# A change to a kernel

A Trainium2 kernel in Tile. Each change is traced through the code before it is run; then its result is given, and at the end why.

## The inputs

From the reference program:

~~~python
D_MODEL = 2048
BATCH = 1
SEQ = 512
DEPTH = 1
GRID_W = 64
N_MIXERS = 2
N_NA_LAYERS = (DEPTH + N_MIXERS - 1) // N_MIXERS
N_MLA_LAYERS = DEPTH // N_MIXERS
RMS_EPS = 1e-6
NA_HEADS = 16
NA_HEAD_DIM = 128
NA_WIDTH = NA_HEADS * NA_HEAD_DIM
NA_KH_MAX = 8
NA_KW = 16
MLA_HEADS = 16
Q_LORA_RANK = 512
KV_LORA_RANK = 512
QK_NOPE_DIM = 128
QK_ROPE_DIM = 64
QK_HEAD_DIM = QK_NOPE_DIM + QK_ROPE_DIM
V_HEAD_DIM = 128
MLA_WIDTH = MLA_HEADS * V_HEAD_DIM
MLA_IN_DIM = Q_LORA_RANK + KV_LORA_RANK + QK_ROPE_DIM + MLA_WIDTH
ROPE_THETA = 10000.0
Q_BLOCK = 128
kernel_name = "hybrid_na_mla_sandwich_encoder"
_drawn_inputs = setup_inputs
def setup_inputs(seed: int = 0) -> dict:
    key = jax.random.key(seed)
    ks = jax.random.split(key, 13)
    def w(k, shape, fan_in):
        return jax.random.normal(k, shape, jnp.float32) * fan_in ** -0.5
    def gain(k, shape):
        return 1.0 + 0.05 * jax.random.normal(k, shape, jnp.float32)
    return {
        "x": jax.random.normal(ks[0], (BATCH, SEQ, D_MODEL), jnp.float32),
        "norm_pre": gain(ks[1], (DEPTH, D_MODEL)),
        "norm_post": gain(ks[2], (DEPTH, D_MODEL)),
        "na_w_in": w(ks[3], (N_NA_LAYERS, D_MODEL, 4 * NA_WIDTH), D_MODEL),
        "na_rpb": 0.1 * jax.random.normal(ks[4], (N_NA_LAYERS, NA_HEADS, 2 * NA_KH_MAX - 1, 2 * NA_KW - 1), jnp.float32),
        "na_w_out": w(ks[5], (N_NA_LAYERS, NA_WIDTH, D_MODEL), NA_WIDTH),
        "mla_w_in": w(ks[6], (N_MLA_LAYERS, D_MODEL, MLA_IN_DIM), D_MODEL),
        "mla_q_norm": gain(ks[7], (N_MLA_LAYERS, Q_LORA_RANK)),
        "mla_w_q_b": w(ks[8], (N_MLA_LAYERS, Q_LORA_RANK, MLA_HEADS * QK_HEAD_DIM), Q_LORA_RANK),
        "mla_kv_norm": gain(ks[9], (N_MLA_LAYERS, KV_LORA_RANK)),
        "mla_w_kv_b": w(ks[10], (N_MLA_LAYERS, KV_LORA_RANK, MLA_HEADS * (QK_NOPE_DIM + V_HEAD_DIM)), KV_LORA_RANK),
        "mla_w_out": w(ks[11], (N_MLA_LAYERS, MLA_WIDTH, D_MODEL), MLA_WIDTH),
    }
def setup_inputs(seed=0):
    import zlib
    import numpy as np
    out = dict(_drawn_inputs(seed))
    spreads = {}
    factors = {}
    for name, (base, spread) in spreads.items():
        noise = np.random.default_rng([zlib.crc32(name.encode()), seed]).standard_normal(out[name].shape)
        drawn = base * np.exp(spread * noise) if base else spread * noise
        out[name] = jnp.asarray(drawn.astype(out[name].dtype))
    for name, factor in factors.items():
        out[name] = (out[name] * factor).astype(out[name].dtype)
    return out
~~~

## The kernel

This version passes the check below. Lines that stand in the diff are not repeated here, as marked.

~~~python
from contextlib import ExitStack
import numpy as np
import concourse.bass as bass
import concourse.tile as tile
from concourse import mybir
from concourse._compat import with_exitstack
from concourse.masks import make_identity
F32 = mybir.dt.float32
F32R = mybir.dt.float32r
AF = mybir.ActivationFunctionType
ALU = mybir.AluOpType
P = 128
D = 2048
L = 512
GRID_W = 64
ROWS = L // GRID_W
HEADS = 16
HD = 128
KW = 16
KT = D // P
# ... lines 21 to 189 stand in the diff
                scalar=-3.0e38,
# ... lines 191 to 217 stand in the diff
            (2, 1, 0, o[:, P : 3 * P]),
            (1, 0, 1, o[:, 0 : 2 * P]),
# ... lines 220 to 226 stand in the diff
                if j == 0:
# ... lines 228 to 393 stand in the diff
            lo = min(max(col - KW // 2, 0), GRID_W - KW)
# ... lines 395 to 402 stand in the diff
    x2 = np.asarray(x).reshape(L, D)
# ... lines 404 to 415 stand in the diff
        "x": x2,
# ... lines 417 to 423 stand in the diff
    feeds = {k: np.ascontiguousarray(v) for k, v in feeds.items()}
    nc = bacc.Bacc("TRN2", target_bir_lowering=False, num_devices=1)
    aps = {k: nc.dram_tensor(f"in_{k}", v.shape, mybir.dt.from_np(v.dtype), kind="ExternalInput").ap() for k, v in feeds.items()}
    out = nc.dram_tensor("out", (L, D), F32, kind="ExternalOutput").ap()
    with tile.TileContext(nc) as tc:
        na_block(tc, *(aps[k] for k in ("xT", "x", "gpre", "gpost", "w_in", "w_out", "rpb", "mask")), out)
    r = run_bass_kernel_spmd(nc, [{f"in_{k}": v for k, v in feeds.items()}], core_ids=[0])
    return r.results[0]["out"].reshape(1, L, D)
~~~

## The check

Each version is built for the chip and then run in the instruction-level simulator with its race detector on. The run must end, and the outputs must be finite and agree with the reference within bounds. A version can fail by a data race, a semaphore race, a deadlock, NaN or inf, wrong values, a read of memory that it has not written, or a refusal by the build. The simulator fills memory that was never written with NaN and refuses most reads of bytes that still belong to an earlier tile. Tile gives a tile its slot at its first write; tiles of one tag take their slots in the order in which the code first writes them, while other ready work may be reordered; a deadlock over slots is found when the kernel is built.

## Change 1, to the kernel above

~~~diff
--- before.py
+++ after.py
@@ -21,169 +21,328 @@
 EPS = 1e-6
 SCALE = HD ** -0.5
 NEG = -1.0e30
-CK = 2
 TBL = 48
-NBIG = 26
 WARM = 8
 SHIFT = P // 2
-STEPS = (
-    (("q", 0), ("k", 0), ("z", 0), ("q", 1)),
-    None,
-    (("k", 1), ("z", 1), ("q", 2), ("k", 2)),
-    (("z", 2), ("q", 3), ("k", 3), ("z", 3)),
-)
+NSTEP = HEADS // 2
+NPASS = 7
+KH = KT // 2
+SLOTS = NPASS * KH
+A11, S1, A12, N2, A22, N4, N3 = range(NPASS)
+B11, B12, B21, B22 = range(4)
+NRAW = 4
+AHEAD = 2
 @with_exitstack
 def na_block(ctx: ExitStack, tc: tile.TileContext, xT, x, gpre, gpost, w_in, w_out, rpb, mask, out):
     nc = tc.nc
     PSUM = bass.MemoryType.PSUM
     cp = ctx.enter_context(tc.tile_pool(name="cp", bufs=1))
     wp = ctx.enter_context(tc.tile_pool(name="wp", bufs=3))
-    hp = ctx.enter_context(tc.tile_pool(name="hp", bufs=KT))
-    ap = ctx.enter_context(tc.tile_pool(name="ap", bufs=2))
-    sp = ctx.enter_context(tc.tile_pool(name="sp", bufs=2))
+    ag = ctx.enter_context(tc.tile_pool(name="ag", bufs=1))
+    ap = ctx.enter_context(tc.tile_pool(name="ap", bufs=4))
+    sp = ctx.enter_context(tc.tile_pool(name="sp", bufs=1))
     pm = ctx.enter_context(tc.tile_pool(name="pm", bufs=1, space=PSUM))
-    px = ctx.enter_context(tc.tile_pool(name="px", bufs=1, space=PSUM))
-    def big(name, dt=F32):
-        return ap.tile([P, L], dt, tag="big", name=name, bufs=NBIG)
+    px = ctx.enter_context(tc.tile_pool(name="px", bufs=2, space=PSUM))
+    dp = ctx.enter_context(tc.tile_pool(name="dp", bufs=1, space=bass.MemoryType.DRAM))
+    def small(tag, name, dt=F32):
+        return ap.tile([P, L], dt, tag=tag, name=name)
+    def pair(name):
+        return ap.tile([P, 2, L], F32, tag="c", name=name, bufs=6)
+    halves = {}
+    def pair_half(i):
+        if i % 2 == 0:
+            halves[i] = pair(f"yg{i}")
+        return halves[i - i % 2][:, i % 2, :]
     gcol = cp.tile([P, KT], F32, name="gcol")
     nc.scalar.dma_start(gcol, gpre)
     nc.scalar.preload_act_table_set("exp_and_others")
-    ones = cp.tile([P, P], F32, name="ones")
-    nc.vector.memset(ones, 1.0)
+    ident = cp.tile([P, P], F32, name="ident")
+    make_identity(nc, ident)
     warm = px.tile([P, P], F32, tag="T", name="warm")
     for i in range(WARM):
-        nc.tensor.matmul(warm, ones, ones, start=True, stop=True)
-    def load_bias(h):
-        raw = sp.tile([P, 7 * TBL + 32], F32, tag="braw", name=f"braw{h}", bufs=1)
-        src = bass.AP(rpb.tensor, rpb.offset + h * 15 * TBL, [[1, 16], [TBL, 8], [1, 7 * TBL + 32]])
-        nc.sync.dma_start(raw, src)
-        bm = sp.tile([P, 3, 256], F32, tag="bm", name=f"bm{h}")
-        rev = bass.AP(raw.tensor, raw.offset + 7 * TBL + 31, [raw.ap[0], [-1, 32], [-TBL, 8]])
-        for i in range(3):
-            nc.vector.tensor_tensor(
-                bm[:, i, :].rearrange("p (a b) -> p a b", b=8),
-                rev,
-                mask_sb[:, i, :].rearrange("p (a b) -> p a b", b=8),
-                ALU.add,
-            )
-        return bm
-    def load_w(src, n, name):
-        raw = wp.tile([P, CK, L], F32, tag="raw", name=f"raw_{name}")
-        nc.sync.dma_start(raw[:, :n, :], src)
-        return raw
-    def split_w(raw, n, name):
-        hi = wp.tile([P, CK, L], F32R, tag="hi", name=f"hi_{name}")
-        lo = wp.tile([P, CK, L], F32R, tag="lo", name=f"lo_{name}")
-        nc.scalar.copy(hi[:, :n, :], raw[:, :n, :])
-        nc.vector.tensor_tensor(lo[:, :n, :], raw[:, :n, :], hi[:, :n, :].bitcast(F32), ALU.subtract)
-        return hi, lo
-    def split(src, name, alloc=None):
-        alloc = alloc or (lambda nm: big(nm, F32R))
-        hi, lo = alloc(f"{name}h"), alloc(f"{name}l")
+        nc.tensor.matmul(warm, ident, ident, start=True, stop=True)
+    mhalf = cp.tile([P, 4], F32, name="mhalf")
+    nc.gpsimd.memset(mhalf, -0.5)
+    mask_sb = cp.tile([P, 3, 32], F32, name="mask_sb")
+    edge = {}
+    for i, zero in ((0, slice(0, 64)), (3, slice(192, 256))):
+        edge[i] = cp.tile([P, 256], F32, name=f"edge{i}")
+        nc.gpsimd.memset(edge[i][:, zero], 0.0)
+    rc = cp.tile([P, 4], F32, name="rc")
+    part = cp.tile([P, 4, 4], F32, name="part")
+    ms = cp.tile([P, 4], F32, name="ms")
+    A = {(k, o): ag.tile([P, 2, 256], F32R, tag=f"a{k}_{o}", name=f"a{k}_{o}") for k in range(KH) for o in range(NPASS)}
+    T = [cp.tile([P, L], F32, name=f"t{k}") for k in range(KH)]
+    def load_t(step, q, k):
+        nc.sync.dma_start(T[k], w_in[step, q, k])
+    def add_t(step, q, k):
+        nc.gpsimd.dma_start(T[k], w_in[step, q, k], accum_op=ALU.add)
+    X = {}
+    def load_x(k, half):
+        kk, late = k % KH, k >= KH
+        if k not in X:
+            if late:
+                X[k] = small("v" if kk < 4 else "z", f"x{k}")
+            elif kk < 4:
+                X[k] = small("qk", f"x{k}")
+            else:
+                if kk % 2 == 0:
+                    X["c", kk] = pair(f"x{k}")
+                X[k] = X["c", kk - kk % 2][:, kk % 2, :]
+        hs = slice(256 * half, 256 * half + 256)
+        nc.sync.dma_start(X[k][:, hs], xT[k][:, hs])
+    def scale_x(k, half):
+        t = X[k][:, 256 * half : 256 * half + 256]
+        nc.scalar.activation(t, t, AF.Copy, scale=gcol[:, k : k + 1])
+        return t
+    def split_a(src, k, o):
+        hi, lo = A[k, o][:, 0, :], A[k, o][:, 1, :]
         nc.scalar.copy(hi, src)
         nc.vector.tensor_tensor(lo, src, hi.bitcast(F32), ALU.subtract)
+    def prep_a(o, k):
+        x0, x1 = (X.get(k), X.get(k + KH))
+        h0, h1 = slice(0, 256), slice(256, 512)
+        if o == A11:
+            split_a(scale_x(k, 0), k, o)
+        elif o == S1:
+            a, b = scale_x(k, 1), scale_x(k + KH, 1)
+            s = sp.tile([P, 256], F32, tag=f"p{1 + k % 2}", name=f"s1_{k}")
+            nc.vector.tensor_tensor(s, a, b, ALU.subtract)
+            split_a(s, k, o)
+        elif o == A12:
+            split_a(scale_x(k + KH, 0), k, o)
+            nc.vector.tensor_tensor(x0[:, h1], x0[:, h0], x0[:, h1], ALU.subtract)
+        elif o == N2:
+            nc.vector.tensor_tensor(x0[:, h0], x1[:, h1], x0[:, h1], ALU.add)
+            split_a(x0[:, h0], k, o)
+        elif o == A22:
+            split_a(x1[:, h1], k, o)
+        elif o == N4:
+            nc.vector.tensor_tensor(x0[:, h0], x1[:, h0], x0[:, h0], ALU.subtract)
+            split_a(x0[:, h0], k, o)
+        else:
+            split_a(x0[:, h1], k, o)
+    x_v = x.rearrange("(r c) d -> c r d", c=GRID_W)
+    out_v = out.rearrange("(r c) d -> c r d", c=GRID_W)
+    def square_x(i):
+        j, n = divmod(i, 4)
+        ns = slice(n * L, (n + 1) * L)
+        t = sp.tile([P, L], F32, tag=("bm", "braw")[i % 2], name=f"sq{i}")
+        if j == 0:
+            nc.sync.dma_start(t[0:64, :], x_v[56:64, :, ns])
+            nc.sync.dma_start(t[64:128, :], x_v[0:8, :, ns])
+        else:
+            nc.sync.dma_start(t, x_v[16 * j - 8 : 16 * j + 8, :, ns])
+        return lambda: nc.scalar.activation(t, t, AF.Square, accum_out=part[:, j, n : n + 1])
+    def rstd():
+        nc.vector.reduce_sum(ms, part, axis=mybir.AxisListType.X)
+        nc.vector.tensor_scalar(ms, ms, 1.0 / D, EPS, ALU.mult, ALU.add)
+        nc.gpsimd.tensor_tensor(rc, ms, mhalf, ALU.pow)
+    NIN = NSTEP * SLOTS
+    NOUT = 4 * KT
+    N = NIN + NOUT
+    def where(m):
+        return m // SLOTS, m % SLOTS // KH, m % KH
+    def is_raw(m):
+        return m >= NIN or where(m)[1] in (2, 5)
+    raws, at_prep = {}, {}
+    seq = [m for m in range(N) if is_raw(m)]
+    for i, m in enumerate(seq):
+        e = max(m - 6, seq[i - NRAW] if i >= NRAW else 0)
+        at_prep.setdefault(e, []).append(m)
+    def load_raw(m):
+        raws[m] = wp.tile([P, L], F32, tag="raw", name=f"raw{m}", bufs=NRAW)
+        if m < NIN:
+            step, p, k = where(m)
+            src = w_in[step, B21 if p == 2 else B22, k]
+        else:
+            n, k = divmod(m - NIN, KT)
+            src = w_out[n, k]
+        nc.sync.dma_start(raws[m], src)
+    W = {}
+    def prep(m):
+        if m < NIN:
+            step, p, k = where(m)
+            if step == 0:
+                prep_a(p, k)
+        src = raws.pop(m) if is_raw(m) else T[k]
+        hi = wp.tile([P, L], F32R, tag="hi", name=f"hi{m}")
+        lo = wp.tile([P, L], F32R, tag="lo", name=f"lo{m}")
+        nc.scalar.copy(hi, src)
+        nc.vector.tensor_tensor(lo, src, hi.bitcast(F32), ALU.subtract)
+        W[m] = (hi, lo)
+        if m < NIN:
+            if p == 0:
+                add_t(step, B12, k)
+            elif p == 1:
+                add_t(step, B22, k)
+            elif p == 3:
+                add_t(step, B21, k)
+            elif p == 4:
+                load_t(step, B12, k)
+                add_t(step, B22, k)
+            elif p == 6 and step + 1 < NSTEP:
+                load_t(step + 1, B11, k)
+        for r in at_prep.get(m, ()):
+            load_raw(r)
+    U, C = {}, {}
+    def chain(p):
+        return "XYXYZYZ"[p]
+    def mm_in(m):
+        step, p, k = where(m)
+        c = chain(p)
+        if p in (0, 1, 4) and k == 0:
+            b = (step + (c == "Y")) % 2
+            U[c] = [pm.tile([P, L], F32, tag=f"u{2 * b + s}", name=f"u{step}{c}{s}") for s in range(2)]
+        hi, lo = W.pop(m)
+        a = A[k, p]
+        ops = [(a[:, i, s * P : (s + 1) * P], w, s) for i, w in ((0, hi), (1, hi), (0, lo)) for s in range(2)]
+        if k == KH - 1:
+            ops.sort(key=lambda op: op[2])
+        seen = set()
+        for n, (l, r, s) in enumerate(ops):
+            nc.tensor.matmul(
+                U[c][s],
+                l,
+                r,
+                start=p in (0, 1, 4) and k == 0 and s not in seen,
+                stop=k == KH - 1 and n in (2, 5),
+                skip_group_check=True,
+            )
+            seen.add(s)
+        if k == KH - 1:
+            combine(step, p)
+    def combine(step, p):
+        u = U[chain(p)]
+        c = C.setdefault(step, {})
+        if p == 0:
+            c["12"] = pair(f"s1_{step}")
+            for s in range(2):
+                nc.scalar.copy(c["12"][:, s, :], u[s])
+        elif p == 1:
+            c["21"] = pair(f"s5_{step}")
+            for s in range(2):
+                nc.scalar.copy(c["21"][:, s, :], u[s])
+        elif p == 2:
+            c["11"] = pair(f"c11_{step}")
+            for s in range(2):
+                if step:
+                    nc.scalar.activation(c["11"][:, s, :], u[s], AF.Copy, scale=rc[:, s : s + 1])
+                else:
+                    nc.scalar.copy(c["11"][:, s, :], u[s])
+        elif p == 3:
+            c["22"] = pair(f"e_{step}")
+            for s in range(2):
+                nc.vector.tensor_tensor(c["22"][:, s, :], u[s], c["12"][:, s, :], ALU.subtract)
+            nc.vector.tensor_tensor(c["21"], c["22"], c["21"], ALU.subtract)
+        elif p == 4:
+            for s in range(2):
+                nc.vector.tensor_tensor(c["22"][:, s, :], u[s], c["22"][:, s, :], ALU.add)
+        elif p == 5:
+            for s in range(2):
+                nc.vector.tensor_tensor(c["12"][:, s, :], u[s], c["12"][:, s, :], ALU.subtract)
+            for s in range(2):
+                if step == 0:
+                    scale_c(c["11"], s, 0)
+                scale_c(c["12"], s, 0)
+        else:
+            for s in range(2):
+                nc.vector.tensor_tensor(c["21"][:, s, :], u[s], c["21"][:, s, :], ALU.subtract)
+                nc.vector.tensor_tensor(c["22"][:, s, :], c["22"][:, s, :], u[s], ALU.subtract)
+            for s in range(2):
+                scale_c(c["21"], s, 2)
+            for s in range(2):
+                scale_c(c["22"], s, 2)
+    def scale_c(t, s, j):
+        nc.scalar.activation(t[:, s, :], t[:, s, :], AF.Copy, scale=rc[:, j + s : j + s + 1])
+    T_of, q_of, k_of, z_of, v_of, bm_of, s_of, p_of, pt_of, col_of, g_of = ({} for _ in range(11))
+    graw = dp.tile([HEADS, P, L], F32, name="graw")
+    def split_v(pr, half):
+        src = C[pr][("12", "22")[half]][:, :, 0:256]
+        hi = ap.tile([P, 2, 256], F32R, tag="v", name=f"vh{pr}_{half}")
+        lo = ap.tile([P, 2, 256], F32R, tag="v", name=f"vl{pr}_{half}")
+        nc.scalar.copy(hi, src)
+        nc.vector.tensor_tensor(lo, src, hi.bitcast(F32), ALU.subtract)
+        v_of[pr, half] = (hi, lo)
+    def turn(h, kind):
+        pr, b = divmod(h, 2)
+        cols, at = (("12", "22"), 256 + b * P) if kind == "z" else (("11", "21"), 2 * b * P + (kind == "k") * P)
+        t = px.tile([P, L], F32, tag="T", name=f"t{kind}{h}")
+        for j in range(4):
+            src = C[pr][cols[j // 2]][:, j % 2, at : at + P]
+            if j:
+                dst = t[:, j * P - SHIFT : (j + 1) * P - SHIFT]
+            else:
+                dst = bass.AP(t.tensor, t.offset + L - SHIFT, [t.ap[0], [SHIFT - L, 2], [1, SHIFT]])
+            nc.tensor.transpose(dst, src, ident)
+        T_of[h, kind] = t
+    def split_q(h):
+        t = T_of.pop((h, "q"))
+        hi, lo = small("qk", f"q{h}h", F32R), small("qk", f"q{h}l", F32R)
+        nc.scalar.activation(hi, t, AF.Copy, scale=SCALE)
+        nc.vector.scalar_tensor_tensor(lo, t, SCALE, hi.bitcast(F32), ALU.mult, ALU.subtract)
+        q_of[h] = (hi, lo)
+    def split(t, name):
+        hi, lo = small("qk", f"{name}h", F32R), small("qk", f"{name}l", F32R)
+        nc.scalar.copy(hi, t)
+        nc.vector.tensor_tensor(lo, t, hi.bitcast(F32), ALU.subtract)
         return hi, lo
-    def mm3(o, a, b, start, stop):
-        ah, al = a
-        bh, bl = b
-        nc.tensor.matmul(o, ah, bh, start=start, stop=False)
-        nc.tensor.matmul(o, ah, bl, start=False, stop=False)
-        nc.tensor.matmul(o, al, bh, start=False, stop=stop)
-    xr, hT = {}, {}
-    def load_x(k, eng):
-        xr[k] = big(f"xr{k}")
-        eng.dma_start(xr[k], xT[k])
-    def take_x(k):
-        hi = hp.tile([P, L], F32R, tag="hi", name=f"hth{k}")
-        lo = hp.tile([P, L], F32R, tag="lo", name=f"htl{k}")
-        nc.scalar.activation(hi, xr[k], AF.Copy, scale=gcol[:, k : k + 1])
-        nc.vector.scalar_tensor_tensor(
-            lo, xr[k], gcol[:, k : k + 1], hi.bitcast(F32), ALU.mult, ALU.subtract
+    def split_k(h):
+        k_of[h] = split(T_of.pop((h, "k")), f"k{h}")
+    def gate0(h):
+        t = T_of[h, "z"]
+        a, m = small("z", f"za{h}"), small("z", f"zm{h}")
+        nc.scalar.activation(a, t, AF.Abs)
+        nc.scalar.activation(m, t, AF.Relu, scale=-1.0)
+        z_of[h] = (a, m)
+    def gate1(h):
+        a, m = z_of[h]
+        nc.scalar.activation(a, a, AF.Tanh, scale=0.5)
+        nc.scalar.activation(m, m, AF.Exp, scale=-1.0)
+    def gate2(h):
+        a, m = z_of[h]
+        nc.vector.scalar_tensor_tensor(a, a, 1.0, m, ALU.add, ALU.mult)
+        nc.vector.tensor_tensor(m, T_of.pop((h, "z")), a, ALU.mult)
+        z_of[h] = m
+    def load_bias(h):
+        raw = sp.tile([P, L], F32, tag="braw", name=f"braw{h}")
+        src = bass.AP(rpb.tensor, rpb.offset + h * 15 * TBL, [[1, 16], [TBL, 8], [1, 7 * TBL + 32]])
+        nc.sync.dma_start(raw[:, 0 : 7 * TBL + 32], src)
+        bm_of[h] = (raw, sp.tile([P, 3, 256], F32, tag="bm", name=f"bm{h}"))
+    def bias(h, i):
+        raw, bm = bm_of[h]
+        rev = bass.AP(raw.tensor, raw.offset + 7 * TBL + 31, [raw.ap[0], [-1, 32], [-TBL, 8]])
+        nc.vector.tensor_tensor(
+            bm[:, i, :].rearrange("p (a b) -> p a b", b=8),
+            rev,
+            mask_sb[:, i, :].unsqueeze(2).to_broadcast([P, 32, 8]),
+            ALU.add,
         )
-        hT[k] = (hi, lo)
-    def square_x(k):
-        nc.scalar.activation(xr[k], xr[k], AF.Square)
-        if k:
-            nc.gpsimd.tensor_tensor(xr[0], xr[0], xr[k], ALU.add)
-    rstd_b = cp.tile([P, L], F32, name="rstd_b")
-    rc = cp.tile([P, 4], F32, name="rc")
-    def rstd_columns():
-        acc = xr[0]
-        pc = px.tile([P, 4], F32, tag="T", name="pc")
-        for t in range(4):
-            nc.tensor.matmul(pc[:, t : t + 1], acc[:, t * P : (t + 1) * P], ones[:, 0:1], start=True, stop=True)
-        ms = cp.tile([P, 4], F32, name="ms")
-        nc.vector.tensor_scalar(ms, pc, 1.0 / D, EPS, ALU.mult, ALU.add)
-        nc.gpsimd.tensor_tensor(rc, ms, mhalf, ALU.pow)
-    def rstd_rows():
-        dg = big("dg")
-        for t in range(4):
-            nc.vector.tensor_scalar(dg[:, t * P : (t + 1) * P], ident, rc[:, t : t + 1], None, ALU.mult)
-        pb = px.tile([P, L], F32, tag="O", name="pb")
-        nc.tensor.matmul(pb, ones, dg, start=True, stop=True)
-        nc.scalar.copy(rstd_b, pb)
-    q_of, k_of, z_of, bm_of, s_of, p_of, pt_of, g_of = ({} for _ in range(8))
-    v_of = {}
-    def evac(kind, ps, h):
-        t = big(f"{kind}{h}")
-        for dst, src in ((slice(0, L - SHIFT), slice(SHIFT, L)), (slice(L - SHIFT, L), slice(0, SHIFT))):
-            if kind == "q":
-                nc.vector.scalar_tensor_tensor(t[:, dst], ps[:, src], SCALE, rstd_b[:, src], ALU.mult, ALU.mult)
-            else:
-                nc.vector.tensor_tensor(t[:, dst], ps[:, src], rstd_b[:, src], ALU.mult)
-        if kind == "q":
-            q_of[h] = split(t, f"q{h}")
-        elif kind == "k":
-            k_of[h] = split(t, f"k{h}")
-        else:
-            z_of[h] = t
-    def evac_v(ps, j, grp):
-        hi, lo = big(f"v{grp}_{j}h", F32R), big(f"v{grp}_{j}l", F32R)
-        s = rc[:, j : j + 1]
-        nc.scalar.activation(hi, ps, AF.Copy, scale=s)
-        nc.vector.scalar_tensor_tensor(lo, ps, s, hi.bitcast(F32), ALU.mult, ALU.subtract)
-        v_of[grp, j] = (hi, lo)
-    def gate(h):
-        z = z_of[h]
-        e = big(f"e{h}")
-        nc.scalar.activation(e, z, AF.Exp, scale=-1.0)
-        nc.vector.tensor_scalar(e, e, 1.0, None, ALU.add)
-        nc.vector.reciprocal(e, e)
-        nc.vector.tensor_tensor(z, z, e, ALU.mult)
     WIN = {0: (0, 64), 1: (64, 256), 2: (192, 0), 3: (256, 192)}
     VALID = {0: (64, 256), 1: (0, 256), 2: (0, 256), 3: (0, 192)}
-    def scores(h):
+    def scores(h, a):
         qh, ql = q_of[h]
         kh, kl = k_of[h]
-        for a, order in ((0, (0, 1)), (1, (3, 2))):
-            s = px.tile([P, L], F32, tag="S", name=f"s{h}_{a}", bufs=2)
-            for i in order:
-                tok, col = WIN[i]
-                mm3(
-                    s[:, col : col + 256],
-                    (qh[:, i * P : (i + 1) * P], ql[:, i * P : (i + 1) * P]),
-                    (kh[:, tok : tok + 256], kl[:, tok : tok + 256]),
-                    True,
-                    True,
+        s = px.tile([P, L], F32, tag="S", name=f"s{h}_{a}")
+        for i in ((0, 1), (3, 2))[a]:
+            tok, col = WIN[i]
+            for n, (l, r) in enumerate(((qh, kh), (qh, kl), (ql, kh))):
+                nc.tensor.matmul(
+                    s[:, col : col + 256], l[:, i * P : (i + 1) * P], r[:, tok : tok + 256], start=n == 0, stop=n == 2
                 )
-            s_of[h, a] = s
-    def softmax(h):
-        bm = bm_of[h]
-        mx = sp.tile([P, 4], F32, tag="mx", name=f"mx{h}")
-        sm = sp.tile([P, 4], F32, tag="sm", name=f"sm{h}")
-        nm = sp.tile([P, 4], F32, tag="nm", name=f"nm{h}")
-        rs = sp.tile([P, 4], F32, tag="rs", name=f"rs{h}")
-        for i in (0, 1, 3, 2):
+        s_of[h, a] = s
+    def add_bias(h, a):
+        if a == 0:
+            col_of[h] = [sp.tile([P, 4], F32, tag=t, name=f"{t}{h}") for t in ("mx", "sm", "nm", "rs")]
+        mx, _, nm, _ = col_of[h]
+        for i in ((0, 1), (3, 2))[a]:
             lo, hi = VALID[i]
             base = 256 * (i % 2)
-            if i in (0, 3):
-                p = edge[i]
-            else:
-                p = sp.tile([P, 256], F32, tag=f"p{i}", name=f"p{h}_{i}")
+            p = edge[i] if i in (0, 3) else sp.tile([P, 256], F32, tag=f"p{i}", name=f"p{h}_{i}")
             nc.vector.tensor_tensor_reduce(
                 out=p[:, lo:hi],
-                in0=s_of[h, i // 2][:, base + lo : base + hi],
-                in1=bm[:, (0, 1, 1, 2)[i], lo:hi],
+                in0=s_of[h, a][:, base + lo : base + hi],
+                in1=bm_of[h][1][:, (0, 1, 1, 2)[i], lo:hi],
                 op0=ALU.add,
                 op1=ALU.max,
                 scale=1.0,
@@ -191,27 +350,33 @@
                 accum_out=mx[:, i : i + 1],
             )
             p_of[h, i] = p
-        nc.vector.tensor_scalar(nm, mx, -1.0, None, ALU.mult)
-        for i in (0, 1, 3, 2):
+        c = slice(2 * a, 2 * a + 2)
+        nc.vector.tensor_scalar(nm[:, c], mx[:, c], -1.0, None, ALU.mult)
+    def exps(h, a):
+        _, sm, nm, rs = col_of[h]
+        for i in ((0, 1), (3, 2))[a]:
             lo, hi = VALID[i]
-            p = p_of[h, i]
-            nc.scalar.activation(
-                p[:, lo:hi], p[:, lo:hi], AF.Exp, bias=nm[:, i : i + 1], accum_out=sm[:, i : i + 1]
-            )
-        nc.vector.reciprocal(rs, sm)
-        for i in (0, 1, 3, 2):
+            p = p_of[h, i][:, lo:hi]
+            nc.scalar.activation(p, p, AF.Exp, bias=nm[:, i : i + 1], accum_out=sm[:, i : i + 1])
+        c = slice(2 * a, 2 * a + 2)
+        nc.vector.reciprocal(rs[:, c], sm[:, c])
+    def norm(h, a):
+        rs = col_of[h][3]
+        for i in ((0, 1), (3, 2))[a]:
             lo, hi = VALID[i]
-            p = p_of[h, i]
-            nc.vector.tensor_scalar(p[:, lo:hi], p[:, lo:hi], rs[:, i : i + 1], None, ALU.mult)
-    def p_tiles(h, a):
+            p = p_of[h, i][:, lo:hi]
+            nc.scalar.activation(p, p, AF.Copy, scale=rs[:, i : i + 1])
+    def turn_p(h, a):
         src = (((0, 0), (3, 1), (0, 1), (1, 0)), ((1, 1), (2, 0), (2, 1), (3, 0)))[a]
-        pt = px.tile([P, L], F32, tag="T", name=f"pt{h}_{a}")
+        t = px.tile([P, L], F32, tag="T", name=f"pt{h}_{a}")
         for j, (i, half) in enumerate(src):
-            p = p_of[h, i]
-            nc.tensor.transpose(pt[:, j * P : (j + 1) * P], p[:, half * P : (half + 1) * P], ident)
-        pt_of[h, a] = split(pt, f"pt{h}_{a}")
+            nc.tensor.transpose(t[:, j * P : (j + 1) * P], p_of[h, i][:, half * P : (half + 1) * P], ident)
+        T_of[h, a] = t
+    def split_p(h, a):
+        pt_of[h, a] = split(T_of.pop((h, a)), f"pt{h}_{a}")
     def pv(h):
-        o = px.tile([P, L], F32, tag="O", name=f"o{h}")
+        o = px.tile([P, L], F32, tag="T", name=f"o{h}")
+        pr, b = divmod(h, 2)
         first = True
         for j, a, half, dst in (
             (0, 0, 0, bass.AP(o.tensor, o.offset, [o.ap[0], [3 * P, 2], [1, P]])),
@@ -220,7 +385,7 @@
             (3, 1, 1, o[:, 2 * P : 4 * P]),
         ):
             ph, pl = pt_of[h, a]
-            vh, vl = (t[:, (h % 4) * P : (h % 4 + 1) * P] for t in v_of[h // 4, j])
+            vh, vl = (t[:, j % 2, b * P : (b + 1) * P] for t in v_of[pr, j // 2])
             m = slice(half * 256, half * 256 + 256)
             for n, (l, r) in enumerate(((vh, ph), (vh, pl), (vl, ph))):
                 rr = r[:, m]
@@ -228,166 +393,167 @@
                     rr = rr.rearrange("p (a b) -> p a b", b=P)
                 nc.tensor.matmul(dst, l, rr, start=first, stop=(j == 3 and n == 2), skip_group_check=True)
                 first = False
-        g = ap.tile([P, L], F32, tag="g", name=f"g{h}", bufs=HEADS)
-        nc.vector.tensor_tensor(g, o, z_of[h], ALU.mult)
-        g_of[h] = g
-    def attend(h):
-        return (
-            lambda: (scores(h), softmax(h)),
-            lambda: gate(h),
-            lambda: p_tiles(h, 0),
-            lambda: p_tiles(h, 1),
-            lambda: pv(h),
-        )
-    NCH = KT // CK
+        T_of[h, "o"] = o
+    def gated(h):
+        g = z_of[h]
+        nc.vector.scalar_tensor_tensor(g, T_of.pop((h, "o")), 0.5, g, ALU.mult, ALU.mult)
+        if h >= HEADS - 2:
+            g_of[h] = g
+    def keep_g(h):
+        if h < HEADS - 2:
+            nc.sync.dma_start(graw[h], z_of[h])
+    G = {}
+    def split_g(h):
+        if h in g_of:
+            g = g_of[h]
+        else:
+            g = small("z", f"gr{h}")
+            nc.sync.dma_start(g, graw[h])
+        def go():
+            k, o = h % KH, h // KH
+            hi, lo = (
+                ag.tile([P, 2, 256], F32R, tag=f"a{k}_{2 * o + i}", name=f"g{h}_{i}").rearrange("p a b -> p (a b)")
+                for i in range(2)
+            )
+            nc.scalar.copy(hi, g)
+            nc.vector.tensor_tensor(lo, g, hi.bitcast(F32), ALU.subtract)
+            G[h] = (hi, lo)
+        return go
     beside = {}
+    def at(m, f, *args):
+        beside.setdefault(m, []).append(lambda: f(*args))
+    HEAD = (
+        (0, turn, "k"),
+        (1, split_k),
+        (1, turn, "q"),
+        (2, split_q),
+        (2, turn, "z"),
+        (3, gate0),
+        (3, scores, 0),
+        (4, gate1),
+        (5, scores, 1),
+        (5, add_bias, 0),
+        (6, gate2),
+        (7, exps, 0),
+        (8, add_bias, 1),
+        (10, exps, 1),
+        (12, norm, 0),
+        (13, norm, 1),
+        (15, turn_p, 0),
+        (16, split_p, 0),
+        (17, turn_p, 1),
+        (18, split_p, 1),
+        (20, pv),
+        (21, gated),
+        (23, keep_g),
+    )
+    def when(h, c):
+        pr, b = divmod(h, 2)
+        base = (pr + 1) * SLOTS
+        return base + c + (3, 26)[b] if pr < NSTEP - 1 else base + (1, 8)[b] + c * 3 // 10
     for h in range(HEADS):
-        step = min(4 * (h // 4) + 2 + h % 4, 16)
-        at = (-4, 0, -2, -1, 1) if h == HEADS - 2 else (0, 0, 2, 3, 4)
-        for c, f in zip(at, attend(h)):
-            beside.setdefault(NCH * step + c, []).append(f)
-    for h, c in ((HEADS - 2, 2), (HEADS - 1, 5)):
-        beside.setdefault(NCH * 16 + c, []).append(lambda h=h: split_g(h))
-    def run_beside(at):
-        for f in beside.get(at, ()):
-            f()
-    load_x(0, nc.sync)
-    ident = cp.tile([P, P], F32, name="ident")
-    make_identity(nc, ident)
-    mhalf = cp.tile([P, 4], F32, name="mhalf")
-    nc.gpsimd.memset(mhalf, -0.5)
-    mask_sb = cp.tile([P, 3, 256], F32, name="mask_sb")
-    edge = {}
-    for i, zero in ((0, slice(0, 64)), (3, slice(192, 256))):
-        edge[i] = cp.tile([P, 256], F32, name=f"edge{i}")
-        nc.gpsimd.memset(edge[i][:, zero], 0.0)
-    ahead, squared = 1, 0
-    for step in range(16):
-        grp = step // 4
-        units = STEPS[step % 4]
-        h0 = 4 * grp
-        plan = [1, 1] + [CK] * ((KT - 2) // CK) if step == 0 else [CK] * (KT // CK)
-        banks = [pm.tile([P, L], F32, tag=f"u{u}", name=f"u{u}_{step}") for u in range(4)]
-        def take(u):
-            if units is None:
-                evac_v(banks[u], u, grp)
-            else:
-                evac(units[u][0], banks[u], h0 + units[u][1])
-        k0 = 0
-        for c, n in enumerate(plan):
-            raw = load_w(w_in[step, k0 : k0 + n].rearrange("k p c -> p k c"), n, f"{step}_{c}")
-            if step == 0:
-                while ahead < min(KT, 2 * (k0 + n)):
-                    load_x(ahead, nc.sync)
-                    ahead += 1
-                for k in range(k0, k0 + n):
-                    take_x(k)
-            hi, lo = split_w(raw, n, f"{step}_{c}")
-            if step == 0:
-                while squared < (KT if k0 + n == KT else k0):
-                    square_x(squared)
-                    squared += 1
-            if step == 0 and c == 4:
-                nc.sync.dma_start(mask_sb, mask)
-            if c == 5:
-                bm_of[h0 + step % 4] = load_bias(h0 + step % 4)
-            if step == 0 and c == 0:
-                for a, b in ((hi, 0), (hi, 1), (lo, 0)):
-                    for u in range(4):
-                        nc.tensor.matmul(
-                            banks[u], a[:, 0, u * P : (u + 1) * P], hT[0][b], start=a is hi and b == 0, stop=False
-                        )
-                k0 += n
-                continue
-            for u in range(4):
-                cs = slice(u * P, (u + 1) * P)
-                for j in range(n):
-                    k = k0 + j
-                    if units is None:
-                        w = (hi[:, j, :], lo[:, j, :])
-                        mm3(banks[u], tuple(t[:, cs] for t in hT[k]), w, k == 0, k == KT - 1)
-                    else:
-                        mm3(banks[u], (hi[:, j, cs], lo[:, j, cs]), hT[k], k == 0, k == KT - 1)
-                if c == len(plan) - 1:
-                    if step:
-                        take(u)
-                    elif u == 0:
-                        rstd_columns()
-                    elif u == 2:
-                        rstd_rows()
-            k0 += n
-            run_beside(NCH * step + c)
-        if step == 0:
-            for u in range(4):
-                take(u)
-    g_split = {}
-    def split_g(h):
-        def alloc(nm):
-            return hp.tile([P, L], F32R, tag="hi" if nm.endswith("h") else "lo", name=f"s{nm}")
-        g_split[h] = split(g_of[h], f"g{h}", alloc)
-    for h in range(HEADS - 2):
-        split_g(h)
-    part = cp.tile([P, 4, 4], F32, name="part")
+        for c, f, *args in HEAD:
+            at(when(h, c), f, h, *args)
+        last = h == HEADS - 1
+        at(when(h, 0) - (2 if last else 11), load_bias, h)
+        for i in range(3):
+            at(when(h, 0) - (0 if last else 7 - i), bias, h, i)
+    for pr in range(NSTEP):
+        at((pr + 1) * SLOTS - 4, split_v, pr, 0)
+        at((pr + 1) * SLOTS + 2, split_v, pr, 1)
+    done = {}
+    def fetch_g(h):
+        done[h] = split_g(h)
+    for h in range(HEADS):
+        if h < HEADS - 2:
+            m = NIN - SLOTS + 17 + 3 * h if h < HEADS - 4 else NIN + h - HEADS + 4
+            at(m, fetch_g, h)
+            at(m + 4, lambda h=h: done.pop(h)())
+        else:
+            at(when(h, 23), lambda h=h: split_g(h)())
+    for i in range(16):
+        pending = {}
+        def begin(i=i):
+            pending[i] = square_x(i)
+        at(10 + 2 * i, begin)
+        at(14 + 2 * i, lambda i=i: pending.pop(i)())
+    at(45, rstd)
+    at(40, lambda: nc.sync.dma_start(mask_sb, mask))
     ms3 = cp.tile([P, 4], F32, name="ms3")
     msy = cp.tile([P, 4], F32, name="msy")
     rcy = cp.tile([P, 4], F32, name="rcy")
-    out_v = out.rearrange("(r c) d -> c r d", c=GRID_W)
-    x_v = x.rearrange("(r c) d -> c r d", c=GRID_W)
-    yg, xres = {}, {}
-    for n in range(4):
-        banks = [pm.tile([P, L], F32, tag=f"u{t}", name=f"y{t}_{n}") for t in range(4)]
-        ns = slice(n * L, (n + 1) * L)
-        gb = big(f"gpost{n}")
-        nc.gpsimd.dma_start(gb, gpost[ns].partition_broadcast(P))
-        ws = {}
-        def mm_out(t, c):
-            ts = slice(t * P, (t + 1) * P)
-            hi, lo = ws[c]
-            for j in range(CK):
-                k = c * CK + j
-                gh, gl = g_split[k]
-                mm3(banks[t], (gh[:, ts], gl[:, ts]), (hi[:, j, :], lo[:, j, :]), k == 0, k == KT - 1)
-        tail = 3 if n == 3 else 0
-        for c in range(NCH):
-            src = w_out[c * CK * P : (c + 1) * CK * P, ns].rearrange("(k p) c -> p k c", p=P)
-            ws[c] = split_w(load_w(src, CK, f"o{n}_{c}"), CK, f"o{n}_{c}")
-            if c < NCH - tail:
+    yg, xres, gb, Y = {}, {}, {}, {}
+    def spare(i, name):
+        return ag.tile([P, L], F32, tag=f"a{i % KH}_{A22 + i // KH}", name=name)
+    def mm_out(m, ts):
+        n, k = divmod(m - NIN, KT)
+        if k == 0:
+            Y[n] = [pm.tile([P, L], F32, tag=f"u{t}", name=f"y{n}_{t}") for t in range(4)]
+        hi, lo = W[m]
+        gh, gl = G[k]
+        for t in ts:
+            tsl = slice(t * P, (t + 1) * P)
+            for i, (l, r) in enumerate(((gh, hi), (gl, hi), (gh, lo))):
+                nc.tensor.matmul(Y[n][t], l[:, tsl], r, start=k == 0 and i == 0, stop=k == KT - 1 and i == 2)
+    def finish(n, t):
+        col = slice(t, t + 1)
+        bank = Y[n][t]
+        y = yg[n, t] = spare(16 + n * 4 + t, f"yg{n}_{t}") if n < 2 else pair_half(n * 4 + t)
+        nc.scalar.activation(y, bank, AF.Square, accum_out=part[:, t, n : n + 1])
+        if n == 2:
+            nc.vector.reduce_sum(ms3[:, col], part[:, t, 0:3], axis=mybir.AxisListType.X)
+            nc.vector.tensor_scalar(ms3[:, col], ms3[:, col], 1.0 / D, EPS, ALU.mult, ALU.add)
+        if n == 3:
+            nc.vector.tensor_scalar(msy[:, col], part[:, t, 3:4], 1.0 / D, ms3[:, col], ALU.mult, ALU.add)
+            nc.gpsimd.tensor_tensor(rcy[:, col], msy[:, col], mhalf[:, 0:1], ALU.pow)
+        nc.vector.tensor_tensor(y, bank, gb[n], ALU.mult)
+        if n == 3:
+            for q in range(4):
+                r = xres[t, q]
+                if q == 1:
+                    nc.scalar.activation(yg[q, t], yg[q, t], AF.Copy, scale=rcy[:, col])
+                    nc.gpsimd.tensor_tensor(r, yg[q, t], r, ALU.add)
+                else:
+                    nc.vector.scalar_tensor_tensor(r, yg[q, t], rcy[:, col], r, ALU.mult, ALU.add)
+                eng = nc.scalar if t == 3 and q % 2 else nc.sync
+                eng.dma_start(out_v[16 * t : 16 * t + 16, :, q * L : (q + 1) * L], r)
+    def load_res(t, q):
+        xres[t, q] = spare(4 * t + q, f"xres{t}_{q}")
+        nc.sync.dma_start(xres[t, q], x_v[16 * t : 16 * t + 16, :, q * L : (q + 1) * L])
+    for k in range(KH):
+        load_x(k, 0)
+        load_t(0, B11, k)
+    for m in range(-AHEAD, N):
+        if m + AHEAD < N:
+            prep(m + AHEAD)
+        if 0 <= m < KH:
+            load_x(m, 1)
+            load_x(m + KH, 1)
+        elif KH <= m < 2 * KH:
+            load_x(m, 0)
+        if m < 0:
+            continue
+        if m < NIN:
+            mm_in(m)
+        else:
+            n, k = divmod(m - NIN, KT)
+            if k == 4:
+                gb[n] = T[n]
+                nc.sync.dma_start(gb[n], gpost[n * L : (n + 1) * L].partition_broadcast(P))
+            if n == 2 and k % 4 == 3:
+                for q in range(4):
+                    load_res(k // 4, q)
+            if k < KT - 2:
+                mm_out(m, range(4))
+            elif k == KT - 1:
                 for t in range(4):
-                    mm_out(t, c)
-            if n == 0:
-                run_beside(NCH * 16 + c)
-            if n == 2 and c % 2 == 1:
-                t = c // 2
-                for m in range(4):
-                    xres[t, m] = big(f"xres{t}_{m}")
-                    nc.sync.dma_start(xres[t, m], x_v[16 * t : 16 * t + 16, :, m * L : (m + 1) * L])
-        for t in range(4):
-            for c in range(NCH - tail, NCH):
-                mm_out(t, c)
-            col = slice(t, t + 1)
-            sq = big(f"ysq{n}_{t}")
-            nc.scalar.activation(sq, banks[t], AF.Square, accum_out=part[:, t, n : n + 1])
-            if n == 2:
-                nc.vector.reduce_sum(ms3[:, col], part[:, t, 0:3], axis=mybir.AxisListType.X)
-                nc.vector.tensor_scalar(ms3[:, col], ms3[:, col], 1.0 / D, EPS, ALU.mult, ALU.add)
-            if n == 3:
-                nc.vector.tensor_scalar(msy[:, col], part[:, t, 3:4], 1.0 / D, ms3[:, col], ALU.mult, ALU.add)
-                nc.gpsimd.tensor_tensor(rcy[:, col], msy[:, col], mhalf[:, 0:1], ALU.pow)
-            y = ap.tile([P, L], F32, tag="g", name=f"yg{n}_{t}", bufs=HEADS)
-            nc.vector.tensor_tensor(y, banks[t], gb, ALU.mult)
-            yg[n, t] = y
-            if n == 3:
-                for m in range(4):
-                    r = xres[t, m]
-                    if m == 1:
-                        nc.scalar.activation(yg[m, t], yg[m, t], AF.Copy, scale=rcy[:, col])
-                        nc.gpsimd.tensor_tensor(r, yg[m, t], r, ALU.add)
-                    else:
-                        nc.vector.scalar_tensor_tensor(r, yg[m, t], rcy[:, col], r, ALU.mult, ALU.add)
-                    eng = nc.scalar if t == 3 and m % 2 else nc.sync
-                    eng.dma_start(out_v[16 * t : 16 * t + 16, :, m * L : (m + 1) * L], r)
+                    mm_out(m - 1, [t])
+                    mm_out(m, [t])
+                    finish(n, t)
+        for f in beside.get(m, ()):
+            f()
 def _mask():
-    m = np.full((P, 3, GRID_W // 2, ROWS), NEG, np.float32)
+    m = np.full((P, 3, GRID_W // 2), NEG, np.float32)
     for typ, i in ((0, 0), (1, 1), (2, 3)):
         for c in range(16):
             col = 16 * i + c
@@ -395,8 +561,8 @@
             for kc in range(32):
                 key = 16 * i - 8 + kc
                 if lo <= key < lo + KW and 0 <= key < GRID_W:
-                    m[c * ROWS : (c + 1) * ROWS, typ, kc, :] = 0.0
-    return np.ascontiguousarray(m.reshape(P, 3, 256))
+                    m[c * ROWS : (c + 1) * ROWS, typ, kc] = 0.0
+    return m
 def kernel(x, norm_pre, norm_post, na_w_in, na_rpb, na_w_out, **unused):
     import concourse.bacc as bacc
     from concourse.bass_utils import run_bass_kernel_spmd
@@ -404,12 +570,14 @@
     xT = x2.reshape(ROWS, GRID_W, KT, P).transpose(2, 3, 1, 0).reshape(KT, P, L)
     xT = np.roll(xT, SHIFT, axis=2)
     gpre = np.asarray(norm_pre)[0].reshape(KT, P).T
-    w5 = np.asarray(na_w_in)[0].reshape(KT, P, 4, HEADS, HD)
-    w_in = []
-    for step in range(16):
-        units = STEPS[step % 4] or [("v", j) for j in range(4)]
-        w_in.append(np.concatenate([w5[:, :, "qkvz".index(a), 4 * (step // 4) + j] for a, j in units], axis=-1))
-    w_in = np.stack(w_in)
+    w5 = np.asarray(na_w_in)[0].reshape(2, KH, P, 4, NSTEP, 2, HD)
+    w_in = np.empty((NSTEP, 2, 2, KH, P, L), np.float32)
+    for half in range(2):
+        for side, units in enumerate((((0, 0), (1, 0), (0, 1), (1, 1)), ((2, 0), (2, 1), (3, 0), (3, 1)))):
+            for i, (kind, b) in enumerate(units):
+                w_in[:, half, side, :, :, i * HD : (i + 1) * HD] = w5[half, :, :, kind, :, b].transpose(2, 0, 1, 3)
+    w_in = w_in.reshape(NSTEP, 4, KH, P, L)
+    w_out = np.asarray(na_w_out)[0].reshape(KT, P, 4, L).transpose(2, 0, 1, 3)
     rpb = np.pad(np.asarray(na_rpb)[0][:, ::-1, ::-1], ((0, 0), (0, 0), (8, TBL - 39)))
     feeds = {
         "xT": xT,
@@ -417,7 +585,7 @@
         "gpre": gpre,
         "gpost": np.asarray(norm_post)[0],
         "w_in": w_in,
-        "w_out": np.asarray(na_w_out)[0],
+        "w_out": w_out,
         "rpb": rpb,
         "mask": _mask(),
     }
~~~

### Trace

1. The diff, hunk by hunk.
- Setup: new constants, pools and tags (`T`, `A`, `qk`, `v`, `z`, `c`), `px` at bufs 2, and a DRAM pool `dp`.
- Input product: seven block products per step (`prep`, `mm_in`, `combine`) on banks `u0`–`u3`. `T[k]` is built by accumulating DMAs, and the row norm comes from `square_x`.
- Attention: q, k and z come from `turn`. Bias, softmax and gate are cut into pieces placed by `HEAD`/`when`. Gated heads go through `graw`.
- Output: `G` and `spare` reuse the `A` tags, `gb` reuses `T`, and `yg` of n = 2 and 3 uses `c` pairs.
- Host: mask [P,3,32], and new layouts for `w_in` and `w_out`.

2. Space. PSUM has `u0`–`u3` at one bank each, plus `T` and `S` at two each, which is 8 banks.
SBUF per partition, in bytes:
- cp small tiles 3264 (gcol 64, ident 512, mask 384, edges 2048, the rest 256), `T` 16384
- `A` 56·2048 = 114688
- wp 8192 + 12288
- ap 24576 for `qk`/`v`/`z` and 24576 for `c`
- sp 2048 + 3072 + 2048 + 128 = 7296

The sum is 211264, against about 208 KiB. It fits with about 1,500 to spare.

3. Is the algebra right? T goes B11, then B11+B12, then +B22, then +B21. After p4, `load_t(step, B12, k)` and `add_t(step, B22, k)` give B12+B22.
The A operands are A11, A21−A22, A12, N2 = A11−A21+A22, A22, N4 = A12−N2 and N3 = A11−A21. The in-place updates of `x0` follow that order.
- X = A11B11 + A12B21 = C11.
- Y − A11B11: S1+N2 = A11 and N2+N4 = A12, giving A11B12 + A12B22 = C12.
- c21 = Z − (N2·T − A11B11) = A21B11 + A22B21.
- c22 takes Z after p4 and loses the full Z after p6, leaving A21B12 + A22B22.

All four are exact.

4. Accumulation flags. `start` is set only at k = 0 of p in (0, 1, 4), once per `s`, and each `s` has its own bank. The p2, p3, p5 and p6 matmuls add where the bits are set. A ScalarE or VectorE read between them leaves the bits alone, and the Trainium skill's PSUM page allows a synchronised read of a partial sum in mid-group.
Banks at step 0: X on u0/u1, Y on u2/u3, Z on u0/u1 after X is copied. Step 1 has X on u2/u3, free after m = 47, and Y on u0/u1, free after m = 55.

5. Who writes x and T before use? `load_x(k,0)` precedes the loop. `load_x(m,1)` and `load_x(m+KH,1)` run at m = 0..7, and S1 is prepared at iterations 6..13. Late half 0 loads run at 8..15, and A12 prep at 14..21. Each half is scaled by gcol once. Accumulating DMAs read T and write it later, so each must follow the previous DMA's completion; all are accesses of one tile, which Tile orders by semaphore.

6. Weight slots. Raw m = 20 is loaded after prep 16 pops its slot, so no `raws` key is missing. `hi`/`lo` have 3 slots. At output k = 15, prep(m+2) wants a fourth while W[m−1] is still in use. It waits for mm_out(m−1,[3]), which depends on neither that copy nor `finish`. No cycle.

7. Norm scales. Tile 0 of the rolled tokens is columns 56–63 then 0–7, as `square_x` loads it; tile j is 16j−8..16j+8. The last square runs at 44, rstd at 45, and the step 0 scaling at 47. `pending` is rebound each loop, yet every closure uses the final dictionary with distinct keys, so it works.

8. Slots of `c`: does the build lock up? Step 0 takes two x pairs and four C pairs. Step 1's s1 and s5 replace the x pairs, last read by N3 prep. Then `c11_1`, at m = 79, needs a step 0 pair, and those live until `turn(1,"z")` at m = 84.
On ScalarE that is a backward wait: turn z of head 1 needs a `T` slot freed by split_k's `nc.scalar.copy`, written later than the c11 copy. In strict code order this would be a cycle.
Slots are given at first write, however, and other ready work may be reordered. split_k, the turns, and the matmuls 80..87 on Y do not use c11 or any later `c` tile. Z at m = 88 does need c11, but comes after turn z. So the wait resolves.

9. Other tags. `qk`: q and k of a head end by scores at c = 5, then four pt halves end at pv, c = 20, before the next head at 26. X[0..3] end by prep 51, X[8..15] by prep 47. `v`: split_v at base−4, with the previous pv at base−10. `bm`: loaded at base−8, after the previous reader at base−22; head 15 loads at 454 after head 14's at 451, and uses it at 457.

10. Turn. Columns: q at 2bP, k at +P, z at 256+bP, matching the host's unit order. The j = 0 destination has offset 448 and step −448, so rolled rows 0–63 go to 448–511 and the rest to 0–63. This transpose output is [P,2,64] against a [P,128] input. The counts agree; whether the builder also compares shapes does not show. Every partition move stays in dim 0.

11. Gate and softmax. (1+tanh(|z|/2))·exp(−relu(−z))·0.5 is sigmoid(z). Slices 2a:2a+2 cover windows 0,1 and 3,2, and `turn_p(h,0)` at 15 follows both norms. Edge zeros stay outside VALID. `mask_sb` arrives at 40, before the first bias at 52.

12. Output. G for h < 8 takes `a{k}_0` and `a{k}_1`, last used at 407; the first `go` is at 413. For h ≥ 8, `a{k}_2` and `a{k}_3` are used up to 423, and go(8) is at 437. Fetch 12 is at 448, after keep_g at 418. G[14] is set at 455 and G[15] at 462, and both are read at 463. `spare` indices 0..23 fall on orders 4..6, with no collision. `gb[n] = T[n]` comes after T's last prep. GpSimd touches no PSUM, and each VectorE op has at most one PSUM input.

13. Weighing. No definite fault stands. The riskiest new access is c11's first write, closed by `turn(1,"z")` not depending on it. The remaining doubt is a build objection to the split transpose output or to that slot order. Forecast: it passes.

Verdict before the run: it passes the check (chance of passing: 77 in 100).

### Result

The version passed the check. It also gave the right result on a Trainium2 chip.

## Why change 1 passed

A near version deadlocked:

~~~text
DeadlockException: Deadlock detected!
Tile tz15_7736 (needed by I-7737, InstMatmult from kernel.py::277) is waiting for a slot of tag 'T' of pool 'px' (bufs=2); all of that tag's slots are held by pt14_1_7713, tq15_7727.
Tile q15h_7732 (needed by I-7734, InstActivation from kernel.py::282) is waiting for a slot of tag 'qk' of pool 'ap' (bufs=4); all of that tag's slots are held by k15h_7723, k15l_7724, pt14_0h_7709, pt14_0l_7710.
Tile hi465_7978 (needed by I-7980, InstTensorCopy from kernel.py::171) is waiting for a slot of tag 'hi' of pool 'wp' (bufs=3); all of that tag's slots are held by hi462_7914, hi463_7949, hi464_7972.
[cut]
~~~

From that version to this one:

~~~diff
--- before.py
+++ after.py
@@ -451,5 +451,5 @@
         pr, b = divmod(h, 2)
         base = (pr + 1) * SLOTS
-        return base + c + (3, 26)[b] if pr < NSTEP - 1 else base + (1, 6)[b] + c // 3
+        return base + c + (3, 26)[b] if pr < NSTEP - 1 else base + (1, 8)[b] + c * 3 // 10
     for h in range(HEADS):
         for c, f, *args in HEAD:
@@ -476,7 +476,7 @@
         def begin(i=i):
             pending[i] = square_x(i)
-        at(12 + 2 * i, begin)
-        at(16 + 2 * i, lambda i=i: pending.pop(i)())
-    at(47, rstd)
+        at(10 + 2 * i, begin)
+        at(14 + 2 * i, lambda i=i: pending.pop(i)())
+    at(45, rstd)
     at(40, lambda: nc.sync.dma_start(mask_sb, mask))
     ms3 = cp.tile([P, 4], F32, name="ms3")
~~~

The tightest place is `qk`, with four slots, in the last pair, where heads 14 and 15 stand closest. With `base + (1, 8)[b] + c * 3 // 10` and base 448, head 14 writes its two `pt` pairs at 453 and 454 and ends them with `pv` at 455. Head 15's `split_k` and `split_q` come at 456, so `q15h` can take slots that `pv` releases.

The near version had `base + (1, 6)[b] + c // 3`. There `split_p(14, 0)`, `split_k(15)` and `split_q(15)` all fell at 454, with `split_p(14, 1)` and `pv(14)` at 455. The message fits: `k15h`, `k15l`, `pt14_0h` and `pt14_0l` hold `qk` while `q15h` waits. Only `pv` releases the `pt14_0` pair, and `pv` needs `pt14_1`, whose `qk` slots come after `q15`'s in code order. Both `T` slots are held by `pt14_1` and `tq15`, so `tz15` waits too; `hi465` is likely a consequence.

The rule comes from the task's statement: tiles of one tag are first written in code order. The message confirms the cycle.

The trace in hindsight. The forecast was right, but no step closed the deciding place. Step 13 names c11's first write as riskiest; the near run locked on `qk` and `T` in the last pair. Step 9 says four pt halves end "before the next head at 26"; in the last pair head 15 starts at 456, just after `pv(14)` at 455. Step 9 also skips the `z` tag, which holds four at 449: `gr12`, `za14`, `zm14`, `gr13`.

Step 8 says the step 0 pairs "live until `turn(1,"z")` at m = 84"; c11 and s5 are last read by `turn(1,"q")` at 83. Step 2's 211264 bytes and step 12's 455 and 462 recount correctly. The result settles the doubts about the split transpose output and the `c` slots.

To carry over. When a schedule formula changes spacing for one special case, such as the last pair of heads, list each shared tag's first writes there in code order. Check that, for each tile that has to wait, the last reader of at least one of the held slots needs neither that tile nor a later one of that tag.
